# A change to a kernel

A Trainium2 kernel in raw Bass. Each change is traced through the code before it is run; then its result is given, and at the end why.

## The inputs

From the reference program:

~~~python
D_MODEL = 1024
BATCH = 1
SEQ = 256
DEPTH = 2
N_MIXERS = 2
N_NSA_LAYERS = (DEPTH + 1) // 2
N_HG_LAYERS = DEPTH // 2
EPS = 1e-6
ROPE_THETA = 10000.0
NSA_HEADS = 16
NSA_KV_GROUPS = 4
NSA_HPG = NSA_HEADS // NSA_KV_GROUPS
NSA_HEAD_DIM = D_MODEL // NSA_HEADS
NSA_Q_W = NSA_HEADS * NSA_HEAD_DIM
NSA_KV_W = NSA_KV_GROUPS * NSA_HEAD_DIM
NSA_IN = 2 * NSA_Q_W + 6 * NSA_KV_W + 3 * NSA_HEADS
CMP_BLOCK = 32
CMP_STRIDE = 16
CMP_HIDDEN = 4 * NSA_HEAD_DIM
SEL_BLOCK = 64
SEL_TOPK = 16
WINDOW = 512
NSA_QBLOCK = 128
HG_EXPAND = 128
HG_HEADS = D_MODEL // HG_EXPAND
HG_KDIM = HG_EXPAND
HG_VDIM = D_MODEL // HG_HEADS
HG_K_W = HG_HEADS * HG_KDIM
HG_V_W = HG_HEADS * HG_VDIM
HG_IN = 2 * HG_K_W + 2 * HG_V_W
HG_CHUNK = 64
kernel_name = "nsa_hgrn2_interleaved_hybrid"
_drawn_inputs = setup_inputs
def setup_inputs(seed: int = 0) -> dict:
    key = jax.random.key(seed)
    ks = jax.random.split(key, 16)
    nrm = lambda k, shape: jax.random.normal(k, shape, jnp.float32)
    w = lambda k, shape, fan_in: nrm(k, shape) * fan_in ** -0.5
    hd = NSA_HEAD_DIM
    return {
        "x": nrm(ks[0], (BATCH, SEQ, D_MODEL)),
        "norm_w": 1.0 + 0.01 * nrm(ks[1], (DEPTH, D_MODEL)),
        "nsa_w_in": w(ks[2], (N_NSA_LAYERS, D_MODEL, NSA_IN), D_MODEL),
        "nsa_pe_k": 0.02 * nrm(ks[3], (N_NSA_LAYERS, CMP_BLOCK, hd)),
        "nsa_pe_v": 0.02 * nrm(ks[4], (N_NSA_LAYERS, CMP_BLOCK, hd)),
        "nsa_wk1": w(ks[5], (N_NSA_LAYERS, CMP_BLOCK * hd, CMP_HIDDEN), CMP_BLOCK * hd),
        "nsa_wk2": w(ks[6], (N_NSA_LAYERS, CMP_HIDDEN, hd), CMP_HIDDEN),
        "nsa_wv1": w(ks[7], (N_NSA_LAYERS, CMP_BLOCK * hd, CMP_HIDDEN), CMP_BLOCK * hd),
        "nsa_wv2": w(ks[8], (N_NSA_LAYERS, CMP_HIDDEN, hd), CMP_HIDDEN),
        "nsa_w_out": w(ks[9], (N_NSA_LAYERS, NSA_Q_W, D_MODEL), NSA_Q_W),
        "hg_w_in": w(ks[10], (N_HG_LAYERS, D_MODEL, HG_IN), D_MODEL),
        "hg_lb_logits": 0.5 * nrm(ks[11], (DEPTH, HG_K_W)),
        "hg_norm": 1.0 + 0.01 * nrm(ks[12], (N_HG_LAYERS, HG_V_W)),
        "hg_w_out": w(ks[13], (N_HG_LAYERS, HG_V_W, D_MODEL), HG_V_W),
        "final_norm": 1.0 + 0.01 * nrm(ks[14], (D_MODEL,)),
    }
def setup_inputs(seed=0):
    import zlib
    import numpy as np
    out = dict(_drawn_inputs(seed))
    spreads = {}
    factors = {'norm_w': 6.819,
     'nsa_pe_k': 8.0,
     'nsa_pe_v': 32.893,
     'hg_norm': 60.462,
     'final_norm': 33.144}
    for name, (base, spread) in spreads.items():
        noise = np.random.default_rng([zlib.crc32(name.encode()), seed]).standard_normal(out[name].shape)
        drawn = base * np.exp(spread * noise) if base else spread * noise
        out[name] = __import__('jax').numpy.asarray(drawn.astype(out[name].dtype))
    for name, factor in factors.items():
        out[name] = (out[name] * factor).astype(out[name].dtype)
    return out
~~~

## The kernel

This version passes the check below. Parts that the changes do not touch are left out, as marked.

~~~python
from contextlib import ExitStack
import numpy as np
import concourse.bass as bass
from concourse import mybir
P = 128
D = 1024
S = 256
KT = D // P
TT = S // P
UW = 512
H, G, R, HD = 16, 4, 4, 64
CB, CS, NC, NP_ = 32, 16, 15, 32
CH = 256
HH = 8
EPS = 1e-6
NEG = -1e30
NQ = 4
IDLE = (5, 1)
LEVELS = [1, 2, 4, 8, 16, 32, 64]
F32 = mybir.dt.float32
FR = mybir.dt.float32r
BF16 = mybir.dt.bfloat16
U8 = mybir.dt.uint8
ALU = mybir.AluOpType
ACT = mybir.ActivationFunctionType
AX = mybir.AxisListType
NSA_Q, NSA_KC, NSA_KS, NSA_KW, NSA_GL, NSA_Z = 0, 1024, 1536, 2048, 2560, 2608
UNITS = [("nsa", NSA_KS), ("nsa", NSA_KC), ("nsa", NSA_KW), ("nsa", NSA_Q), ("nsa", NSA_Q + UW),
# ... lines 29 to 31 left out
U_KS, U_KC, U_KW, U_Q0, U_Q1, U_Z0, U_Z1, U_O0, U_O1 = range(9)
V_V0, V_V1, V_F0, V_Q0, V_F1, V_Q1, V_Z0, V_Z1, V_O0, V_O1 = range(9, 19)
NRAW = 2
NS = 3
ITEMS = [(0, gp, 2 * gp + g2, rp, None) for gp in range(2) for rp in range(2) for g2 in range(2)]
ITEMS += [(1, gp, 2 * gp + g2, rp, b) for gp in range(2) for rp in range(2) for b in range(2)
          for g2 in range(2)]
NI = len(ITEMS)
NPAIR = NI // 2
JOBS = [(i, gp) for i in range(2) for gp in range(2)]
PAIR_JOB = [JOBS.index(ITEMS[2 * m][:2]) for m in range(NPAIR)]
JOB_LAST = [max(m for m in range(NPAIR) if PAIR_JOB[m] == j) for j in range(4)]
Z_ORDER = [(V_Z0, 0), (V_Z1, 0), (V_Z0, 1), (V_Z1, 1)]
STEPS_L = ["diag"] + LEVELS
BEFORE = (3, 3, 2, 0, 0, 0, 5, 0, 3)
AMONG = (13, 15, 16, 21, 22, 23)
ACT_TURNS = (6, 8, 9, 10, 12, 14, 16, 17, 18, 19, 20, 21)
def schedule():
    out = []
    def add(*step, banks=()):
        out.append((step, tuple(banks)))
    def pa(u, t, bank, slices=range(4)):
        for sl in slices:
            add("pa", u, t, sl, banks=(bank,))
    def pb(u, m2, bank, slices=range(4)):
        for sl in slices:
            add("pb", u, m2, sl, banks=(bank,))
    def stage(j):
        for half in range(2):
            add("stage", j, half, banks=(4 + half,))
# ... lines 62 to 70 left out
    pa(U_KS, 1, 3)
    pb(U_KC, 0, 0, range(0, 3))
    add("rs", banks=(6,))
    pb(U_KC, 0, 0, range(3, 4))
    pb(U_KC, 1, 1)
    stage(0)
    add("cmp1", 0, banks=(6,))
# ... lines 78 to 94 left out
    pa(U_Q1, 1, 1)
    z = [(u, m2, sl) for u in (U_Z0, U_Z1) for m2 in range(2) for sl in range(4)]
    fill = [(("pb",) + s, 2 + s[1]) for s in z]
    fill += [(("pa", u, 0, sl), 2 + (u - U_O0)) for u in (U_O0, U_O1) for sl in range(4)]
    def filler(n):
        for _ in range(n):
            if fill:
                step, bank = fill.pop(0)
                add(*step, banks=(bank,))
    filler(BEFORE[0])
    stage(6)
# ... lines 106 to 110 left out
    filler(BEFORE[3])
    add("scT", 0, banks=(7,))
    add("sc", 1, banks=(7,))
    filler(BEFORE[4])
    add("s", 0, banks=(4,))
    add("s", 1, banks=(5,))
    filler(BEFORE[5])
    add("scT", 1, banks=(7,))
    filler(BEFORE[6])
    add("pcT", 0, banks=(7,))
    add("s", 2, banks=(6,))
    filler(BEFORE[7])
    add("pcT", 1, banks=(1,))
    filler(BEFORE[8])
    for n in range(NI):
        add("pt", n, banks=(7,))
        if n + NS < NI:
            add("s", n + NS, banks=(4 + n % NS,))
        if n >= 2:
            m = n // 2 - 1
            add("pv", m, n % 2, banks=(PAIR_JOB[m] % 2,))
        filler(AMONG.count(n))
    for c2 in range(2):
        add("pv", NPAIR - 1, c2, banks=(PAIR_JOB[NPAIR - 1] % 2,))
    filler(len(fill))
    pa(U_O0, 1, 4)
    pa(U_O1, 1, 5, range(0, 2))
    add("hT", 1, 0, 0, banks=(0,))
    add("hT", 1, 0, 1, banks=(1,))
    pa(U_O1, 1, 5, range(2, 4))
    pa(V_V0, 0, 2)
    pa(V_V1, 0, 3, range(0, 2))
    add("hT", 1, 1, 0, banks=(6,))
    add("hT", 1, 1, 1, banks=(7,))
    pa(V_V1, 0, 3, range(2, 4))
    pa(V_V0, 1, 0)
    pa(V_V1, 1, 1)
    for hh, (uf, uq) in enumerate(((V_F0, V_Q0), (V_F1, V_Q1))):
        pb(uf, 0, 2)
        pb(uf, 1, 3)
        pb(uq, 0, 0)
        pb(uq, 1, 1)
    zs = [(("pa", u, t, sl), 2 * (u - V_Z0) + t) for u, t in Z_ORDER for sl in range(4)]
    slot = 0
    for lv in range(len(STEPS_L)):
        for hh in range(2):
            for c in range(TT):
                add("lev", lv, hh, c, banks=(4 + 2 * hh + c,))
            if slot % 4 != 3:
                step, bank = zs.pop(0)
                add(*step, banks=(bank,))
            slot += 1
    for hh in range(2):
        add("cross", hh, banks=(4 + 2 * hh,))
        if hh == 0:
            step, bank = zs.pop(0)
            add(*step, banks=(bank,))
    for hh in range(2):
        add("o", 0, hh, banks=(hh,))
    for step, bank in zs:
        add(*step, banks=(bank,))
    for q in range(2):
        add("yT", 0, q, banks=(4 + q,))
    for hh in range(2):
        add("o", 1, hh, banks=(2 + hh,))
    pa(V_O0, 0, 0)
    pa(V_O1, 0, 1, range(0, 2))
    for q in range(2):
        add("yT", 1, q, banks=(6 + q,))
    pa(V_O1, 0, 1, range(2, 4))
    pa(V_O0, 1, 2)
    pa(V_O1, 1, 3)
    return out
def bank_key(step):
    if step[0] in ("pa", "pb"):
        return step[:3]
    if step[0] == "pv":
        return ("pv", PAIR_JOB[step[1]])
    return step
SCHEDULE = schedule()
def bank_uses():
    uses, filled, last = {}, [0] * 8, {}
    open_ = {}
    for n, (step, banks) in enumerate(SCHEDULE):
        for b in banks:
            key = bank_key(step)
            if key not in uses:
                uses[key] = (b, filled[b])
                filled[b] += 1
            assert uses[key][0] == b and (b not in open_ or open_[b] == key or filled[b] == uses[key][1] + 1), step
            assert filled[b] == uses[key][1] + 1, step
            open_[b] = key
            last[key] = n
    return uses, last
USES, LAST = bank_uses()
UNIT_FIRST, UNIT_LAST = {}, {}
for _n, (_step, _) in enumerate(SCHEDULE):
    if _step[0] in ("pa", "pb"):
        UNIT_FIRST.setdefault(_step[1], _n)
        UNIT_LAST[_step[1]] = _n
def split_places():
    places, before = ({}, {}), 0
    for u in range(2, len(UNITS)):
        free, used = UNIT_LAST[u - 2], UNIT_FIRST[u]
        for q in range(NQ):
            before = n = max(before, min(used - 1, free + SPREAD[u][q]))
            assert n < used
            places[0].setdefault(n, []).append((u, q))
            places[1].setdefault(min(used - 1, n + LAG), []).append((u, q))
    return places
FIRST_ORDER = (("w", 0), ("h", 0), ("h", 1), ("w", 1), ("h", 2), ("h", 3), ("w", 2), ("w", 3), ("h", 4), ("h", 5), ("w", 4),
               ("h", 6), ("h", 7), ("w", 5), ("w", 6), ("w", 7))
def split_count(u, kk):
    return kk + 1 if u == 0 else KT + NQ * (u - 1) + kk // 2 + 1
SPREAD = {U_KW: (3, 3, 4, 5), U_Q0: (0, 2, 3, 3), U_Q1: (3, 3, 8, 13), U_Z0: (0, 6, 7, 7),
          U_Z1: (1, 2, 4, 11), U_O0: (12, 18, 32, 39), U_O1: (32, 38, 46, 54), V_V0: (0, 0, 0, 2),
          V_V1: (0, 0, 1, 1), V_F0: (0, 0, 0, 0), V_Q0: (0, 0, 1, 3), V_F1: (0, 4, 4, 5),
          V_Q1: (1, 2, 2, 4), V_Z0: (0, 0, 2, 3), V_Z1: (3, 4, 11, 23), V_O0: (0, 3, 5, 8),
          V_O1: (4, 5, 5, 6)}
GATED_LAG = 2
LAG = 2
SPLIT_HI_AT, SPLIT_LO_AT = split_places()
def program(nc, t_in, out):
    with ExitStack() as ctx:
        def sb(name, shape, dt=F32, scope=ctx):
            return scope.enter_context(nc.sbuf_tensor(name, shape, dt))
        raw = sb("raw", [P, NRAW, KT, UW])
        w_hi = sb("w_hi", [P, 2, KT, UW], FR)
        w_lo = sb("w_lo", [P, 2, KT, UW], FR)
        x = sb("x_res", [P, TT, D])
        h_hi = sb("h_hi", [P, KT, S], FR)
        h_lo = sb("h_lo", [P, KT, S], FR)
        g_row = sb("g_row", [P, D])
        g_cols = sb("g_cols", [P, KT])
        ident = sb("ident", [P, P])
        ident_r = sb("ident_r", [P, P], FR)
        fold = sb("fold", [P, HD])
        ident_b = sb("ident_b", [P, P], BF16)
        tri_b = sb("tri_b", [P, P], BF16)
        rope = sb("rope", [P, 4, TT, HD])
        rope_c = sb("rope_c", [P, 2, HD])
        c_mask = sb("c_mask", [P, TT, NP_])
        c_valid = sb("c_valid", [P, TT])
        l_mask = sb("l_mask", [P, len(LEVELS), P], U8)
        pe_t = sb("pe_t", [P, 2, CS])
        w2 = sb("w2", [P, 2, 2, HD])
        lbl = sb("lbl", [P, 2, HH])
        lb = sb("lb", [P, 6, HH])
        stat = sb("stat", [P, 3, 5, TT])
        eps_t = sb("eps_t", [P, 1])
        nmax = sb("nmax", [P, NI, 4])
        rsum = sb("rsum", [P, NI, 4])
        rrec = sb("rrec", [P, NI, 4])
        scl = sb("scl", [P, NI, 4])
        gate = sb("gate", [P, TT, 48])
# ... lines 266 to 309 left out
        attn = sb("attn", [P, TT, HH, P], F32, hg)
        l_land = attn[:].rearrange("p t h q -> p (t h q)")[:, 0:len(LEVELS) * P]
        attx = sb("attx", [P, HH, P], F32, hg)
        v_hg = sb("v_hg", [P, TT, D], F32, hg)
# ... lines 314 to 317 left out
        bank = [ctx.enter_context(nc.psum_tensor(f"bank{b}", [P, 512], F32)) for b in range(8)]
        def sem(name):
            return ctx.enter_context(nc.semaphore(name))
# ... lines 321 to 380 left out
        q_f = sem("q_f")
        qa_up = sem("qa_up")
        kb_up = sem("kb_up")
        ft_up = sem("ft_up")
        z_g = sem("z_g")
# ... lines 386 to 392 left out
        def wait_full(eng, key):
            b, k = USES[key]
            eng.wait_ge(filled[b], k + 1)
        def wait_taken(eng, key):
            b, k = USES[key]
            eng.wait_ge(drained[b], k + 1)
        def taken(key):
            return drained[USES[key][0]]
        def bk(key):
            return bank[USES[key][0]]
        def wait_residual(eng, u, t):
            wait_taken(eng, ("pa", u, t))
            wait_taken(eng, ("pa", u + 1, t))
        def wait_unit_used(eng, u):
            wait_full(eng, bank_key(SCHEDULE[UNIT_LAST[u]][0]))
        def wait_pv(eng, it):
            m = it // 2
            if m == JOB_LAST[PAIR_JOB[m]]:
                wait_full(eng, ("pv", PAIR_JOB[m]))
            else:
                eng.wait_ge(pv_done, m + 1 - sum(j < m for j in JOB_LAST))
        def bc(ap, n, at):
            shape = list(ap.shape)
            return ap.unsqueeze(at).broadcast_to(shape[:at] + [n] + shape[at:])
        def level_totals(s, hh):
            hs = slice(4 * hh, 4 * hh + 4)
            if s == 1:
                return fg[:, hs]
            at = S - 2 * S // s
            return ft[:, hs, at:at + S // s]
        def skipped(lv):
            return LEVELS[lv - 1] if lv and LEVELS[lv - 1] >= 16 else 0
        def totals(s, hh):
            return level_totals(s, hh).rearrange("p h (b u) -> p h b u", u=2)
        def scale_item(pool, it):
            pool.wait_ge(scale_d, it + 1)
            nb = 4 if ITEMS[it][0] == 0 else 2
            v = lambda ap: ap.rearrange("p (a b) -> p a b", a=nb)
            pb_ = prob[:, it % (NS + 1)]
            nc.gpsimd.tensor_tensor(v(pb_), v(pb_), bc(scl[:, it, 0:nb], 512 // nb, 2),
                                    ALU.mult).then_inc(scaled, 1)
        def split_parts(u, q):
            if u not in (U_Z0, U_Z1):
                sl = slice(2 * q, 2 * q + 2)
                return [(w_hi[:, u % 2, sl], raw[:, u % NRAW, sl], w_lo[:, u % 2, sl])]
            tile = lambda w, kk: w[:, u % 2, kk].rearrange("p (r g d) -> p r g d", r=R, d=HD)
            return [(tile(w_hi, kk), raw[:, u % NRAW, kk].rearrange("p (g r d) -> p r g d", r=R, d=HD), tile(w_lo, kk))
                    for kk in (2 * q, 2 * q + 1)]
        CONST_LOADS = [(rope_c[:], t_in["c_rope_c"]), (c_mask[:], t_in["c_mask"]),
# ... lines 442 to 445 left out
        N_CONST = len(CONST_LOADS)
        STAGE = [(U_KS, 0), (U_KS, 1), (U_KW, 0), (U_KW, 1), (U_Q0, 0), (U_Q0, 1), (U_Q1, 0), (U_Q1, 1)]
        block = ctx.enter_context(nc.Block())
        def load_w1(eng, kv):
            w = t_in["w1" + kv].rearrange("(a j d) h -> a d j h", a=2, d=HD)
            for a in range(2):
                eng.dma_start(w1[a * HD:(a + 1) * HD], w[a]).then_inc(w1_in["kv".index(kv)], 16)
        @block.sync
        def _(sp):
            sp.dma_start(x[:, 0], t_in["x"][0:P, :]).then_inc(x_in[0], 16)
            for u, (kind, col) in enumerate(UNITS):
                if u == 1:
                    sp.dma_start(rope[:], t_in["c_rope"]).then_inc(rope_in, 16)
# ... lines 459 to 489 left out
        def raw_count(u):
            return 16 * sum(4 if UNITS[m][0] == "nsa_out" else 2 for m in range(u % NRAW, u + 1, NRAW) if m >= NRAW)
        @block.tensor
        def _(pe):
            def mm(o, lhsT, rhs, start, stop):
                return nc.tensor.matmul(o, lhsT, rhs, start=start, stop=stop, skip_group_check=True)
            def parts(u, kk):
                pe.wait_ge(lo_done, split_count(u, kk))
            def act_ready(L, t, u):
                if u in (U_O0, U_O1):
                    pe.wait_ge(y_lo, 2 * t + 2)
                elif u in (V_O0, V_O1):
                    for q in range(2):
                        wait_taken(pe, ("yT", t, q))
                else:
                    for q in range(2 if L else 4):
                        wait_taken(pe, ("hT", L, t, q))
            for n, (step, banks) in enumerate(SCHEDULE):
                kind = step[0]
                key = bank_key(step)
                if kind == "idle":
                    if step[1] == 0:
                        pe.wait_ge(rp_zero, 1)
                    for _ in range(IDLE[step[1]]):
                        mm(bank[0][:, 0:S], rp[:, 0, 0:P], rp[:, 0, 0:S], True, True)
                    continue
                b, k = USES[key]
                ps = bank[b]
                first = not any(bank_key(s) == key for s, _ in SCHEDULE[:n])
                last_of_bank = LAST[key] == n
# ... lines 520 to 541 left out
                elif kind == "pa" and step[1] == 0:
                    _, u, t, sl = step
                    two = (2 * sl, 2 * sl + 1)
                    hi = [h_hi[:, kk, t * P:(t + 1) * P] for kk in two]
                    for j, kk in enumerate(two):
                        pe.wait_ge(hi_done, split_count(u, kk))
                        pe.wait_ge(h0_hi, KT * t + kk + 1)
                        mm(ps[:], hi[j], w_hi[:, u, kk], kk == 0, False)
                    for j, kk in enumerate(two):
                        parts(u, kk)
                        mm(ps[:], hi[j], w_lo[:, u, kk], False, False)
                        wait_taken(pe, ("hT", 0, t, kk // 2))
                        m = mm(ps[:], h_lo[:, kk, t * P:(t + 1) * P], w_hi[:, u, kk], False, kk == KT - 1)
                elif kind == "pa":
                    _, u, t, sl = step
                    if sl == 0:
                        act_ready(0 if u <= U_O1 else 1, t, u)
                    for kk in (2 * sl, 2 * sl + 1):
                        parts(u, kk)
                        hi = h_hi[:, kk, t * P:(t + 1) * P]
                        mm(ps[:], hi, w_hi[:, u % 2, kk], kk == 0, False)
                        mm(ps[:], hi, w_lo[:, u % 2, kk], False, False)
                        m = mm(ps[:], h_lo[:, kk, t * P:(t + 1) * P], w_hi[:, u % 2, kk], False, kk == KT - 1)
                elif kind == "pb":
                    _, u, m2, sl = step
                    if m2 == 0 and sl == 0:
                        for t in range(TT):
                            act_ready(0 if u <= U_O1 else 1, t, u)
                    j = 2 * m2 + sl // 2
                    for kk in range(4 * (sl % 2), 4 * (sl % 2) + 4):
                        parts(u, kk)
                        o = ps[:, (j % 2) * S:(j % 2 + 1) * S]
# ... lines 574 to 584 left out
                elif kind == "cmp1":
                    kv = step[1]
                    wait_taken(pe, ("pb", U_KC, kv))
                    pe.wait_ge(flat_zero, 1)
                    pe.wait_ge(w1_in[kv], 32)
# ... lines 590 to 648 left out
                            keys = k2[:, part, :, g, 0:P] if i == 0 else k2[:, part, br, g]
                            mm(ps[:, r2 * S:(r2 + 1) * S], q2[:, h, i * P:(i + 1) * P], keys, r2 == 0 and part == 0, False)
                    if i == 0:
                        m = mm(ps[:], ident_b[:], bc(tri_b[:], 4, 1), False, True)
                    else:
                        m = mm(ps[:].rearrange("p (r k q) -> p r k q", r=2, k=2)[:, :, 1], ident_b[:], bc(tri_b[:], 2, 1), False, True)
                elif kind == "pt":
                    it = step[1]
                    pe.wait_ge(scaled, it + 1)
                    for c in range(4):
                        m = nc.tensor.transpose(ps[:, c * P:(c + 1) * P], prob[:, it % (NS + 1), c * P:(c + 1) * P], ident[:])
                elif kind == "pv":
                    pair = (2 * step[1], 2 * step[1] + 1)
                    i, gp = ITEMS[pair[0]][:2]
                    if first:
                        wait_taken(pe, ("cmp2", 1))
                        wait_taken(pe, ("pcT", i))
                        mm(ps[:], vc_bd[:, gp], p_ct[:, i], True, False)
                    if step[2] == 0:
                        for it in pair:
                            wait_taken(pe, ("pt", it))
                    c2 = step[2]
                    for it in pair:
                        _, _, g, rp_, br = ITEMS[it]
                        vb, kt = (c2, 0) if i == 0 else (br, c2)
                        o = ps[(g % 2) * HD:(g % 2 + 1) * HD, rp_ * S:(rp_ + 1) * S].rearrange("p (r q) -> p r q", r=2)
                        probs = prob_t[:, it % 4].rearrange("p (r c q) -> p c r q", r=2, c=2)[:, c2]
                        m = mm(o, v_tok[:, kt, vb, g], probs, False, last_of_bank)
                elif kind == "lev":
                    _, lv, hh, c = step
                    if lv == 0:
                        for m2 in range(2):
                            wait_taken(pe, ("pb", (V_Q0, V_Q1)[hh], m2))
                        pe.wait_ge(k_lin, hh + 1)
                    elif lv == 1:
                        pe.wait_ge(q_f, hh + 1)
                    else:
                        pe.wait_ge(qa_up, 2 * (lv - 2) + hh + 1)
                        pe.wait_ge(kb_up, 2 * (lv - 2) + hh + 1)
                    for j in range(4):
                        h = 4 * hh + j
                        s = skipped(lv)
                        m = mm(ps[0:P - s, j * P + s:(j + 1) * P], kb[:, h, c * P:(c + 1) * P - s], qa[:, h, c * P + s:(c + 1) * P],
                               True, True)
                elif kind == "cross":
                    hh = step[1]
                    lv = len(STEPS_L)
                    pe.wait_ge(qa_up, 2 * (lv - 2) + hh + 1)
                    pe.wait_ge(kb_up, 2 * (lv - 2) + hh + 1)
                    for j in range(4):
                        h = 4 * hh + j
                        m = mm(ps[:, j * P:(j + 1) * P], kb[:, h, 0:P], qa[:, h, P:2 * P], j == 0, j == 3)
                elif kind == "o":
                    _, c, hh = step
                    wait_taken(pe, ("lev", len(STEPS_L) - 1, hh, c))
                    if c == 1:
                        wait_taken(pe, ("cross", hh))
                    for j in range(4):
                        h = 4 * hh + j
                        o = ps[:, j * P:(j + 1) * P]
                        m = mm(o, attn[:, c, h], v_hg[:, c, h * P:(h + 1) * P], j == 0, c == 0 and j == 3)
                        if c == 1:
                            m = mm(o, attx[:, h], v_hg[:, 0, h * P:(h + 1) * P], False, j == 3)
                elif kind == "yT":
                    _, c, q = step
                    pe.wait_ge(o_norm, 2 * c + q + 1)
                    for j in range(4):
                        col = (4 * q + j) * P
                        m = nc.tensor.transpose(ps[:, j * P:(j + 1) * P], y_hg[:, c, col:col + P], ident[:])
                if last_of_bank:
                    m.then_inc(filled[b], 1)
                elif kind == "pv" and step[2] == 1:
                    m.then_inc(pv_done, 1)
        HI_KEYS = [step for step, _ in SCHEDULE if step[0] == "yT" or step[:2] == ("hT", 1)]
        def squares(act, norm, t):
            unused = stg[:, 0].rearrange("p c q -> p (c q)") if norm == 0 else xn_1 if (norm, t) == (1, 0) else junk[:]
            nc.scalar.activation(unused, x[:, t], ACT.Square, accum_out=stat[:, norm, 0, t:t + 1]).then_inc(sumsq, 1)
            act.wait_ge(sumsq, TT * norm + t + 1)
            act.wait_ge(eps_set, 1)
            nc.scalar.activation(stat[:, norm, 1, t:t + 1], stat[:, norm, 0, t:t + 1], ACT.Sqrt,
                                 scale=1.0 / D, bias=eps_t[:]).then_inc(root, 1)
        @block.scalar
        def _(act):
            def split_hi(u, quarters=range(NQ)):
                if u >= 2:
                    wait_unit_used(act, u - 2)
                if u >= NRAW:
                    act.wait_ge(raw_in[u % NRAW], raw_count(u))
                for q in quarters:
                    if u == 1:
                        act.wait_ge(second_in[q // 2], 16)
                    for dst, src, _ in split_parts(u, q):
                        m = nc.scalar.activation(dst, src, ACT.Copy)
                    m.then_inc(hi_done, 1)
            def h0_hi_part(t, kk):
                wait_full(act, ("hT", 0, t, kk // 2))
                ps = bk(("hT", 0, t, kk // 2))
                nc.scalar.activation(h_hi[:, kk, t * P:(t + 1) * P], ps[:, kk % 2 * P:(kk % 2 + 1) * P], ACT.Copy,
                                     scale=g_cols[:, kk:kk + 1]).then_inc(h0_hi, 1)
# ... lines 748 to 751 left out
            wait_taken(act, ("gc",))
            for n, (step, _) in enumerate(SCHEDULE):
                kind, key = step[0], bank_key(step)
                if LAST.get(key) == n:
# ... lines 756 to 841 left out
                    elif kind == "s":
# ... lines 843 to 852 left out
                        m.then_inc(taken(key), 1)
                    elif kind == "pb" and step[1] in (U_Z0, U_Z1):
                        u, m2 = step[1], step[2]
                        act.wait_ge(z_scaled, 2 * (u - U_Z0) + m2 + 1)
                        r0 = 4 * (u - U_Z0) + 2 * m2
                        z_rows = lambda r: zT[:, r:r + 2].rearrange("p k s -> p (k s)")
                        held = u == U_Z1 and m2 == 0
                        nc.scalar.activation(z_rows(r0), ps[:], ACT.Copy if held else ACT.Silu).then_inc(taken(key), 1)
                        if u == U_Z1 and m2 == 1:
                            wait_taken(act, ("pb", U_Z1, 0))
                            nc.scalar.activation(z_rows(r0 - 2), z_rows(r0 - 2), ACT.Silu).then_inc(z_silu, 1)
                    elif kind == "pa" and step[1] in (V_V0, V_V1):
                        u, t = step[1], step[2]
                        wait_full(act, key)
                        nc.scalar.activation(v_hg[:, t, (u - V_V0) * UW:(u - V_V0 + 1) * UW], ps[:], ACT.Copy).then_inc(taken(key), 1)
                    elif kind == "pb" and step[1] in (V_F0, V_F1, V_Q0, V_Q1):
                        u, m2 = step[1], step[2]
                        is_f = u in (V_F0, V_F1)
                        h0 = 4 * (u in (V_F1, V_Q1)) + 2 * m2
                        wait_full(act, key)
                        nc.scalar.activation((fg if is_f else qa)[:, h0:h0 + 2], ps[:].rearrange("p (k s) -> p k s", k=2),
                                             ACT.Sigmoid if is_f else ACT.Silu).then_inc(taken(key), 1)
                    elif kind == "pa" and step[1] in (V_Z0, V_Z1):
                        u, t = step[1], step[2]
                        wait_full(act, key)
                        nc.scalar.activation(z_hg[:, t, (u - V_Z0) * UW:(u - V_Z0 + 1) * UW], ps[:], ACT.Silu).then_inc(taken(key), 1)
                    elif kind == "o":
                        _, c, hh = step
# ... lines 881 to 887 left out
                    elif kind == "pv":
# ... lines 889 to 891 left out
                        nc.scalar.activation(h_hi[half], zT[half], ACT.Copy).then_inc(y_hi, 1)
                    if key == ("pb", U_KC, 1):
                        act.wait_ge(wg_in, 16)
                        nc.scalar.activation(wg_hi[:], wg[:], ACT.Copy).then_inc(wg_hi_d, 1)
                        act.wait_ge(const_in, 16 * N_CONST)
                        nc.scalar.activation(tri_b[:], tri, ACT.Copy).then_inc(idents, 1)
                    if key == ("pb", V_F0, 0):
                        act.wait_ge(levels_in, 16)
                        nc.scalar.activation(l_mask[:].rearrange("p l q -> p (l q)"), l_land, ACT.Copy).then_inc(masks_cast, 1)
# ... lines 901 to 904 left out
                    if key == ("pa", U_O1, 1):
                        act.wait_ge(root, TT + 1)
                        wait_residual(act, U_O0, 1)
                        squares(act, 1, 1)
                    if kind == "pa" and step[1] == V_O0:
                        t = step[2]
                        wait_taken(act, key)
# ... lines 912 to 925 left out
        def _(dve):
            steps = [0]
            def step_(ins):
                ins.then_inc(vec_step, 1)
                steps[0] += 1
            def settled():
                dve.wait_ge(vec_step, steps[0])
            V = nc.vector
            def split_lo(u, quarters=range(NQ)):
                for q in quarters:
                    dve.wait_ge(hi_done, split_count(u, 2 * q))
                    for hi, src, lo in split_parts(u, q):
                        m = V.tensor_tensor(lo, src, hi.bitcast(F32), ALU.subtract)
                    m.then_inc(lo_done, 1)
            def gated_lo(job):
                i, gp = JOBS[job]
                half = (slice(None), slice(4 * gp, 4 * gp + 4), slice(i * P, (i + 1) * P))
                dve.wait_ge(y_hi, job + 1)
                V.tensor_tensor(h_lo[half], zT[half], h_hi[half].bitcast(F32), ALU.subtract).then_inc(y_lo, 1)
            def norm(nrm, t, dst, g_n, sig):
                dve.wait_ge(root, TT * nrm + t + 1)
                V.reciprocal(stat[:, nrm, 2, t:t + 1], stat[:, nrm, 1, t:t + 1]).then_inc(rstd, 1)
                dve.wait_ge(rstd, TT * nrm + t + 1)
                dve.wait_ge(g_in[g_n], 16)
                V.scalar_tensor_tensor(dst, x[:, t], stat[:, nrm, 2, t:t + 1], g_row[:], ALU.mult, ALU.mult).then_inc(sig, 1)
# ... lines 951 to 972 left out
            def h0_lo_part(t, kk):
                hk = ("hT", 0, t, kk // 2)
                dve.wait_ge(h0_hi, KT * t + kk // 2 * 2 + 2)
                part = (slice(None), kk, slice(t * P, (t + 1) * P))
                m = V.scalar_tensor_tensor(h_lo[part], bk(hk)[:, kk % 2 * P:(kk % 2 + 1) * P], g_cols[:, kk:kk + 1],
                                           h_hi[part].bitcast(F32), ALU.mult, ALU.subtract)
                if kk % 2:
                    m.then_inc(taken(hk), 1)
            def rstd_diag(t):
                dve.wait_ge(root, t + 1)
                V.reciprocal(stat[:, 0, 2, t:t + 1], stat[:, 0, 1, t:t + 1]).then_inc(rstd, 1)
                dve.wait_ge(rstd, t + 1)
                dve.wait_ge(ident_in, 16)
                V.tensor_scalar(diag[:, t], ident[:], stat[:, 0, 2, t:t + 1], None, ALU.mult).then_inc(diag_set, 1)
            for n, (step, _) in enumerate(SCHEDULE):
                kind, key = step[0], bank_key(step)
                if LAST.get(key) == n:
# ... lines 990 to 1013 left out
                    elif kind == "pa" and step[1] in (U_KS, U_KW, U_Q0, U_Q1):
# ... lines 1015 to 1038 left out
                        else:
                            V.scalar_tensor_tensor(b_[:, :, hf:HD], xin[:, :, 0:hf], rs, bc(si[:, hf:HD], nh, 1), ALU.mult,
                                                   ALU.mult).then_inc(taken(key), 1)
                    elif key[0:2] == ("pb", U_KC):
                        kv = step[2]
                        wait_full(dve, key)
# ... lines 1045 to 1061 left out
                    elif kind == "gl":
                        wait_full(dve, key)
                        V.tensor_tensor(ps[0:48, 0:S], ps[0:48, 0:S], rs_row[0:48], ALU.mult).then_inc(gl_scaled, 1)
                    elif kind == "pb" and step[1] in (U_Z0, U_Z1):
                        wait_full(dve, key)
                        both = ps[:].rearrange("p (j s) -> p j s", j=2)
# ... lines 1068 to 1141 left out
                    elif kind == "pv":
# ... lines 1143 to 1146 left out
                        dve.wait_ge(z_silu, 1)
                        for m2 in range(2):
                            wait_taken(dve, ("pb", U_Z1, m2))
                        V.tensor_tensor(zT[half], ps[:].rearrange("p (k s) -> p k s", k=4), zT[half], ALU.mult).then_inc(taken(key), 1)
                        if job == 3:
                            gated_lo(job)
                    elif kind == "pa" and step[1] in (U_O0, U_O1, V_O0, V_O1):
                        u, t = step[1], step[2]
                        c = (u - (U_O0 if u <= U_O1 else V_O0)) * UW
                        wait_full(dve, key)
                        V.tensor_tensor(x[:, t, c:c + UW], x[:, t, c:c + UW], ps[:], ALU.add).then_inc(taken(key), 1)
                        if u in (V_O0, V_O1):
                            wait_taken(dve, key)
                            dve.wait_ge(g_in[3], 16)
                            V.tensor_tensor(y_hg[:, t, c:c + UW], x[:, t, c:c + UW], g_row[:, c:c + UW], ALU.mult).then_inc(x_g, 1)
                        if u == V_O1:
                            dve.wait_ge(root, TT * 2 + t + 1)
                            V.reciprocal(stat[:, 2, 2, t:t + 1], stat[:, 2, 1, t:t + 1]).then_inc(rstd, 1)
                            dve.wait_ge(rstd, TT * 2 + t + 1)
                            dve.wait_ge(x_g, 2 * t + 2)
                            for half in (y_hg[:, t, 0:UW], y_hg[:, t, UW:D]):
                                V.tensor_scalar(half, half, stat[:, 2, 2, t:t + 1], None, ALU.mult).then_inc(done_row, 1)
                    elif kind == "pb" and step[1] in (V_F0, V_F1) and step[2] == 1:
                        hh = int(step[1] == V_F1)
                        for m2 in range(2):
                            wait_taken(dve, ("pb", step[1], m2))
                        for h in range(4 * hh, 4 * hh + 4):
                            m = V.tensor_scalar(fg[:, h], fg[:, h], lb[:, 5, h:h + 1], lb[:, 4, h:h + 1], ALU.mult, ALU.add)
                        m.then_inc(f_lin, 1)
                        dve.wait_ge(f_lin, hh + 1)
                        V.tensor_scalar(kb[:, 4 * hh:4 * hh + 4], fg[:, 4 * hh:4 * hh + 4], -1.0, 1.0, ALU.mult, ALU.add).then_inc(k_lin, 1)
                    elif kind == "lev":
                        _, lv, hh, c = step
                        dst = attn[:, c, 4 * hh:4 * hh + 4]
                        src = ps[:].rearrange("p (h t) -> p h t", h=4)
                        wait_full(dve, key)
                        if lv == 0:
                            dve.wait_ge(masks_cast, 1)
                            V.tensor_tensor(dst, src, bc(ident[:], 4, 1), ALU.mult).then_inc(taken(key), 1)
                        else:
                            s = LEVELS[lv - 1]
                            keys = slice(0, P - skipped(lv))
                            cut = lambda ap: ap.rearrange("p h (b u s) -> p h b u s", u=2, s=s)[:, :, :, 1]
                            V.copy_predicated(cut(dst[keys]), cut(bc(l_mask[:, lv - 1], 4, 1)[keys]), cut(src[keys])).then_inc(taken(key), 1)
                        if c == 1:
                            hs = slice(4 * hh, 4 * hh + 4)
                            if lv == 0:
                                V.tensor_tensor(qa[:, hs], qa[:, hs], fg[:, hs], ALU.mult).then_inc(q_f, 1)
                            else:
                                half = qa[:, hs].rearrange("p h (b u s) -> p h b u s", u=2, s=s)[:, :, :, 1]
                                if lv == 1:
                                    dve.wait_ge(q_f, hh + 1)
                                else:
                                    dve.wait_ge(qa_up, 2 * (lv - 2) + hh + 1)
                                    dve.wait_ge(ft_up, 7 * hh + lv - 1)
                                V.tensor_tensor(half, half, bc(totals(s, hh)[:, :, :, 0], s, 3), ALU.mult).then_inc(qa_up, 1)
                    elif kind == "cross":
                        hh = step[1]
                        wait_full(dve, key)
                        V.tensor_copy(attx[:, 4 * hh:4 * hh + 4], ps[:].rearrange("p (h t) -> p h t", h=4)).then_inc(taken(key), 1)
                    elif kind == "o":
                        _, c, hh = step
                        o = 2 * c + hh
                        ys = y_hg[:, c, hh * UW:(hh + 1) * UW]
                        sq = fg[:].rearrange("p h s -> p (h s)")[:, o * 512:(o + 1) * 512]
                        dve.wait_ge(o_sq, o + 1)
                        V.tensor_reduce(ostat[:, c, 0, 4 * hh:4 * hh + 4], sq.rearrange("p (h v) -> p h v", h=4), AX.X, ALU.add).then_inc(o_sum, 1)
                        dve.wait_ge(z_g, Z_ORDER.index((V_Z0 + hh, c)) + 1)
                        V.tensor_tensor(ys, ps[:], z_hg[:, c, hh * UW:(hh + 1) * UW], ALU.mult).then_inc(taken(key), 1)
                        if hh == 1:
                            dve.wait_ge(o_root, c + 1)
                            V.reciprocal(ostat[:, c, 2], ostat[:, c, 1]).then_inc(o_rstd, 1)
                            dve.wait_ge(o_rstd, c + 1)
                            for half in range(2):
                                wait_taken(dve, ("o", c, half))
                                y4 = y_hg[:, c, half * UW:(half + 1) * UW].rearrange("p (h v) -> p h v", h=4)
                                V.tensor_tensor(y4, y4, bc(ostat[:, c, 2, 4 * half:4 * half + 4], P, 2), ALU.mult).then_inc(o_norm, 1)
                    if key == ("pa", U_O1, 0):
                        norm(1, 0, xn_1, 2, normed)
                    if key == ("pa", U_O1, 1):
                        norm(1, 1, y_hg[:, 1], 2, normed)
                for job in range(3):
                    if n == LAST[("pv", job)] + GATED_LAG:
                        gated_lo(job)
                for u, q in SPLIT_LO_AT.get(n, []):
                    split_lo(u, [q])
        @block.gpsimd
        def _(pool):
            GP = nc.gpsimd
            row = lambda ap: ap.unsqueeze(0).broadcast_to([P, D])
            GP.memset(hidT[:], 0.0).then_inc(zeros, 1)
            GP.memset(kc_pad[:].bitcast(F32), 0.0).then_inc(zeros, 1)
            GP.memset(vc_bd[:], 0.0).then_inc(zeros, 1)
            for n, (step, _) in enumerate(SCHEDULE):
                kind, key = step[0], bank_key(step)
                if LAST.get(key) == n:
                    if kind == "pa" and step[1] in (U_KS, U_KW, U_Q0, U_Q1):
# ... lines 1244 to 1247 left out
                        if is_k:
                            pool.wait_ge(r_ab, j + 1)
                        else:
                            wait_taken(pool, key)
                        if j:
                            pool.wait_ge(r_lo, j)
                        GP.tensor_tensor(rp[:, 2, 0:w], rp[:, 0, 0:w], rp[:, 1, 0:w], ALU.add).then_inc(r_sum, 1)
                        pool.wait_ge(r_hi, j + 1)
                        if is_k:
                            v = lambda ap: ap.rearrange("p g (u d) -> p g u d", u=2)
                            GP.tensor_tensor(v(stg[:, j % 2, 4:8]), bc(rp[:, 2, 0:w].rearrange("p (g d) -> p g d", d=HD), 2, 2),
                                             v(stg[:, j % 2, 0:4]).bitcast(F32), ALU.subtract).then_inc(r_lo, 1)
                        else:
                            GP.tensor_tensor(stg[:, j % 2, :, HD:P], rp[:, 2].rearrange("p (h d) -> p h d", d=HD),
                                             stg[:, j % 2, :, 0:HD].bitcast(F32), ALU.subtract).then_inc(r_lo, 1)
                    elif kind == "pt":
                        it = step[1]
                        if it == 0:
                            for first in range(NS):
                                scale_item(pool, first)
                        if it + NS < NI:
                            scale_item(pool, it + NS)
                        if it + NS == NI - 1:
                            pool.wait_ge(z_scaled, 4)
                            pool.dma_start(g_row[:], row(t_in["norm_w"][1])).then_inc(g_in[2], 16)
                    elif kind == "pb" and step[1] in (V_F0, V_F1) and step[2] == 1:
                        hh = int(step[1] == V_F1)
                        pool.wait_ge(f_lin, hh + 1)
                        for lv, s in enumerate(LEVELS):
                            if lv:
                                pool.wait_ge(ft_up, 7 * hh + lv)
                            tt = totals(s, hh)
                            GP.tensor_tensor(level_totals(2 * s, hh), tt[:, :, :, 0], tt[:, :, :, 1], ALU.mult).then_inc(ft_up, 1)
                    elif kind == "lev" and step[1] >= 1 and step[3] == 1:
                        _, lv, hh, c = step
                        s = LEVELS[lv - 1]
                        wait_full(pool, key)
                        if lv == 1:
                            pool.wait_ge(k_lin, hh + 1)
                            pool.wait_ge(f_lin, hh + 1)
                        else:
                            pool.wait_ge(kb_up, 2 * (lv - 2) + hh + 1)
                            pool.wait_ge(ft_up, 7 * hh + lv - 1)
                        half = kb[:, 4 * hh:4 * hh + 4].rearrange("p h (b u s) -> p h b u s", u=2, s=s)[:, :, :, 0]
                        GP.tensor_tensor(half, half, bc(totals(s, hh)[:, :, :, 1], s, 3), ALU.mult).then_inc(kb_up, 1)
                    elif kind == "pa" and step[1] in (V_Z0, V_Z1):
                        u, t = step[1], step[2]
                        wait_taken(pool, key)
                        pool.wait_ge(g_in[1], 16)
                        zs = z_hg[:, t, (u - V_Z0) * UW:(u - V_Z0 + 1) * UW]
                        GP.tensor_tensor(zs, zs, g_row[:, (u - V_Z0) * UW:(u - V_Z0 + 1) * UW], ALU.mult).then_inc(z_g, 1)
                        if u == V_Z1 and t == 1:
                            pool.wait_ge(z_g, 4)
                            pool.dma_start(g_row[:], row(t_in["final_norm"])).then_inc(g_in[3], 16)
                    if key == ("hT", 1, 1, 1):
                        wait_full(pool, key)
                        pool.wait_ge(normed, TT)
                        pool.dma_start(l_land, t_in["c_levels"].rearrange("p l q -> p (l q)")).then_inc(levels_in, 16)
                        pool.dma_start(g_row[:], row(t_in["hg_norm"])).then_inc(g_in[1], 16)
def shape_constants():
    f = np.float32
    half = HD // 2
    inv = (f(10000.0) ** (-np.arange(half, dtype=f) / f(half))).astype(f)
    def table(pos, scale):
        ang = pos.astype(f)[:, None] * inv[None, :]
        co, si = np.cos(ang), np.sin(ang)
        return np.concatenate([co, co], 1) * f(scale), np.concatenate([-si, si], 1) * f(scale)
    pos = np.arange(S)
    q, k = table(pos, HD ** -0.5), table(pos, 1.0)
    rope = np.stack([q[0], q[1], k[0], k[1]]).astype(f)
    rope = rope.reshape(4, TT, P, HD).transpose(2, 0, 1, 3)
    end = np.arange(NP_) * CS + CB - 1
    c = table(end, 1.0)
    rope_c = np.tile(np.stack(c, 1), (G, 1, 1)).astype(f)
    seen = (end[None, :] <= pos[:, None]) & (np.arange(NP_) < NC)[None, :]
    c_mask = np.where(seen, 0.0, NEG).astype(f).reshape(TT, P, NP_).transpose(1, 0, 2)
    c_valid = seen.any(1).astype(f).reshape(TT, P).T
    a = np.arange(P)
    tri = np.where(a[None, :] <= a[:, None], 0.0, NEG).astype(f)
# ... lines 1327 to 1330 left out
def kernel(x, norm_w, nsa_w_in, nsa_pe_k, nsa_pe_v, nsa_wk1, nsa_wk2, nsa_wv1, nsa_wv2, nsa_w_out,
# ... lines 1332 to 1347 left out
    t_in = {k[3:]: nc.dram_tensor(k, v.shape, mybir.dt.from_np(v.dtype), kind="ExternalInput").ap() for k, v in arrays.items()}
    t_in["ident"] = t_in["c_ident"]
    out = nc.dram_tensor("out", (S, D), F32, kind="ExternalOutput").ap()
# ... lines 1351 to 1354 left out
~~~

## The check

Each version is built for the chip and then run in the instruction-level simulator with its race detector on. The run must end, and the outputs must be finite and agree with the reference within bounds. A version can fail by a data race, a semaphore race, a deadlock, NaN or inf, wrong values, a read of memory that it has not written, or a refusal by the build. The simulator fills memory that was never written with NaN and refuses most reads of bytes that still belong to an earlier tile.

## Change 1, to the kernel above

~~~diff
--- before.py
+++ after.py
@@ -145,21 +145,24 @@
     pa(V_V1, 0, 3, range(2, 4))
     pa(V_V0, 1, 0)
     pa(V_V1, 1, 1)
-    for hh, (uf, uq) in enumerate(((V_F0, V_Q0), (V_F1, V_Q1))):
-        pb(uf, 0, 2)
-        pb(uf, 1, 3)
-        pb(uq, 0, 0)
-        pb(uq, 1, 1)
+    for m2 in range(2):
+        pb(V_F0, m2, 2 + m2)
+    for m2 in range(2):
+        pb(V_Q0, m2, m2)
     zs = [(("pa", u, t, sl), 2 * (u - V_Z0) + t) for u, t in Z_ORDER for sl in range(4)]
-    slot = 0
-    for lv in range(len(STEPS_L)):
-        for hh in range(2):
+    under = ([(("pb", V_F1, m2, sl), 2 + m2) for m2 in range(2) for sl in range(4)]
+             + [(("pb", V_Q1, m2, sl), m2) for m2 in range(2) for sl in range(4)],
+             zs[:14])
+    for hh in range(2):
+        done = 0
+        for lv in range(len(STEPS_L)):
+            for n in range((lv + 1) * len(under[hh]) // len(STEPS_L) - done):
+                step, bank = under[hh][done]
+                add(*step, banks=(bank,))
+                done += 1
             for c in range(TT):
                 add("lev", lv, hh, c, banks=(4 + 2 * hh + c,))
-            if slot % 4 != 3:
-                step, bank = zs.pop(0)
-                add(*step, banks=(bank,))
-            slot += 1
+    zs = zs[14:]
     for hh in range(2):
         add("cross", hh, banks=(4 + 2 * hh,))
         if hh == 0:
@@ -224,8 +227,8 @@
     return kk + 1 if u == 0 else KT + NQ * (u - 1) + kk // 2 + 1
 SPREAD = {U_KW: (3, 3, 4, 5), U_Q0: (0, 2, 3, 3), U_Q1: (3, 3, 8, 13), U_Z0: (0, 6, 7, 7),
           U_Z1: (1, 2, 4, 11), U_O0: (12, 18, 32, 39), U_O1: (32, 38, 46, 54), V_V0: (0, 0, 0, 2),
-          V_V1: (0, 0, 1, 1), V_F0: (0, 0, 0, 0), V_Q0: (0, 0, 1, 3), V_F1: (0, 4, 4, 5),
-          V_Q1: (1, 2, 2, 4), V_Z0: (0, 0, 2, 3), V_Z1: (3, 4, 11, 23), V_O0: (0, 3, 5, 8),
+          V_V1: (0, 0, 1, 1), V_F0: (0, 0, 0, 0), V_Q0: (0, 0, 1, 3), V_F1: (0, 2, 4, 5),
+          V_Q1: (1, 3, 5, 7), V_Z0: (2, 5, 8, 11), V_Z1: (2, 5, 8, 11), V_O0: (0, 3, 5, 8),
           V_O1: (4, 5, 5, 6)}
 GATED_LAG = 2
 LAG = 2
~~~

### Trace

**Step 1. Hunks in order.**
- Hunk 1a, `schedule()`: the `V_F0, V_Q0, V_F1, V_Q1` block becomes `V_F0` on banks 2 and 3, then `V_Q0` on banks 0 and 1.
- Hunk 1b: `under[0]` holds the 16 slices of `V_F1` (banks 2, 3) and `V_Q1` (banks 0, 1). `under[1]` is `zs[:14]`.
- Hunk 1c: the `lev` loops turn from level-outer, half-inner into half-outer, level-inner. The keys `("lev", lv, hh, c)` stay on banks `4 + 2 * hh + c`. Semaphores counted along this order are `qa_up`, `kb_up`, `ft_up`, `q_f`, `k_lin` and `f_lin`.
- Hunk 1d: `zs = zs[14:]` leaves two slices for the tail.
- Hunk 2, `SPREAD`: new offsets for `V_F1, V_Q1, V_Z0, V_Z1`, which move the splits of `raw` into `w_hi`/`w_lo`.

**Step 2. Does the schedule still import?** Number the first `V_F0` slice 0. `V_F0` fills 0 to 7 and `V_Q0` 8 to 15. For half 0, `(lv + 1) * 16 // 8 - done` is 2 at every level, so level lv has slices at 16+4lv and 17+4lv and levs at 18+4lv and 19+4lv. `V_F1` takes 16, 17, 20, 21, 24, 25, 28, 29, and `V_Q1` takes 32 to 45. Half 1 has cumulative counts 1, 3, 5, 7, 8, 10, 12, 14, and its last lev is 77. The tail is cross 78, z 79, cross 80, `o` 81 and 82, z 83, and `V_O0` from 88.

On banks 0 to 3 each key finishes before the next key of its bank starts. The last two z slices are `V_Z1` t=1 on bank 3, while `o` 0 takes banks 0 and 1. The asserts in `bank_uses` hold.

**Step 3. Does `assert n < used` in `split_places` hold?**
- `V_F1`: free 7, used 16, places 7, 9, 11, 12.
- `V_Q1`: free 15, used 32, places 16, 18, 20, 22.
- `V_Z0`: free 29, used 48, places 31, 34, 37, 40.
- `V_Z1`: free 45, first used at 56, places 47, 50, 53, then min(55, 56) = 55.
- `V_O0`: free 71, used 88, places 71, 74, 76, 79.
- `V_O1`: free 83, used 92, places 87, 88, 88, 89.

All lie below `used` and never step back, so nothing stops the build here.

**Step 4. Are the counts that depend on `hh` alone still met?** `k_lin`, `f_lin` and `q_f` wait for `hh + 1`, and each half still signals once, half 0 first. `V_F1` m2=1 ends at 29, so VectorE raises `f_lin` and `k_lin` to 2 there. `ft_up` gets seven increments from half 0, then seven from half 1. Its waits use `7 * hh + lv - 1`, or `7 * hh + lv` in the GpSimd loop that raises it, and both are half-major. These fit the new order.

**Step 5. Do `qa_up` counts fit the new order?** The waits use `2 * (lv - 2) + hh + 1`, which numbers increments as (lv 1, hh 0), (lv 1, hh 1), (lv 2, hh 0), and so on. The sole incrementer is VectorE in the branch `if c == 1`, `lv >= 1`: `V.tensor_tensor(half, half, ...).then_inc(qa_up, 1)`, once per (lv, hh).

Half 0 by hand:
- lv 0, levs 18 and 19: only `q_f` is raised, to 1.
- lv 1, levs 22 and 23: TensorE waits `q_f >= 1`, which is met. VectorE waits the same and raises `qa_up` to 1.
- lv 2, levs 26 and 27: TensorE waits `qa_up >= 1`, met. VectorE waits `qa_up >= 1` and `ft_up >= 1`, met, and raises it to 2.
- lv 3, levs 30 and 31: TensorE executes `pe.wait_ge(qa_up, 2 * (lv - 2) + hh + 1)` = 3. The value is 2.

**Step 6. Can any other increment supply the third count?** In the old order, (lv 2, hh 0) was increment 3, because (lv 1, hh 1) had been number 2. Now (lv 1, hh 1) belongs to schedule entry 54, behind the waiting entry 30. VectorE's next `qa_up` increment is at entry 31. It needs `wait_full(dve, key)` for `("lev", 3, 0, 1)`, a matmul TensorE has not issued. Even if it were issued, VectorE has its own `dve.wait_ge(qa_up, 3)` before the increment that would make 3. Both queues stop, and each engine runs one in-order stream, so neither can reach half 1.

**Step 7. Is `kb_up` the same?** GpSimd raises it for lv 1 (to 1) and lv 2 (to 2) of half 0. Between them and lv 3 it does the half-1 `ft_up` products at entry 29. These need `f_lin >= 2`, reached by VectorE from `V_F1`, whose split places 7 to 12 precede the stall. At entry 31 it waits `wait_full` for the lv 3 key, then `kb_up >= 3` with the value 2. TensorE also waits `kb_up >= 3`. This is a second, independent cycle.

**Step 8. Could something fail before entry 30?** The new overlap is ScalarE writing `fg[:, 4:8]` from `V_F1` while half 0 works on heads 0 to 3: different columns. `kb[:, 4:8]` written by VectorE at 29 is likewise apart from the `kb[:, 0:4]` that TensorE and GpSimd use. The `V_F1` split writes `w_hi[:, 1]` only after `wait_unit_used(act, u - 2)`, the last `V_F0` slice. The first mask use waits `masks_cast`, set by ScalarE at `("pb", V_F0, 0)`, entry 3. PSUM banks 2 and 3 are refilled for `V_F1`; the line where TensorE waits for `drained` is left out, but it is keyed per bank use in the unchanged code, and the counters come from `USES`, which follow the new schedule. No earlier fault shows.

**Step 9. Hunk 1d and the tail.** `cross` waits for `2 * (8 - 2) + hh + 1` = 13 or 14, matching 14 increments in total. Only the intermediate counts break, and execution never gets this far.

**Step 10. Weighing.** The build's asserts should pass, and the race-prone overlaps up to entry 29 use separate heads or guarded slots. At level 3 of half 0, `qa_up` and `kb_up` stand at 2 against waits of 3, and every supplier of the third increment is behind those waits on every schedule. The forecast is a deadlock of TensorE, VectorE and GpSimd.

Verdict before the run: it deadlocks (chance of passing: 2 in 100).

### Result

The version deadlocked.

~~~text
DeadlockException: Deadlock detected!
simulate(): machine quiescent with 8 timeline(s) still parked — deadlock:
  Core 0: DVE waits for PE, PE waits for DVE.
  Core 0: DVE is stuck at I-4215 (CopyPredicated, kernel.py:1193): filled4 (Sem131) is 22 and must be >= 23. PE I-2299 (Matmult, kernel.py:498) would add 1, but comes 4 instructions after I-2295, where PE is stuck; 6 more instructions would add to it.
  Core 0: PE is stuck at I-2295 (EventSemaphore, just before kernel.py:498): qa_up (Sem185) is 2 and must be >= 3. DVE I-4220 (TensorTensor, kernel.py:1205) would add 1, but comes 3 instructions after I-4215, where DVE is stuck; 11 more instructions would add to it.
  Core 0: SP is stuck at I-122 (DMACopy, kernel.py:486): lo_done (Sem122) is 64 and must be >= 68. DVE I-4222 (TensorTensor, kernel.py:941) would add 1, but comes 4 instructions after I-4215, where DVE is stuck; 15 more instructions would add to it.
  Core 0: PL is stuck at I-4546 (EventSemaphore, just before kernel.py:1295): filled5 (Sem132) is 22 and must be >= 23. PE I-2306 (Matmult, kernel.py:498) would add 1, but comes 9 instructions after I-2295, where PE is stuck; 5 more instructions would add to it.
  Core 0: ACT is stuck at I-3511 (Activation, kernel.py:876): filled0 (Sem127) is 8 and must be >= 9. PE I-2389 (Matmult, kernel.py:498) would add 1, but comes 70 instructions after I-2295, where PE is stuck; 3 more instructions would add to it.
~~~

## Trying a fix

Steps 5 to 7 found this: `pe` at I-2295 sees `qa_up` at 2 against 3, while `dve` at I-4215 needs `filled4` at 23. A repair must number `qa_up` and `kb_up` half-major, `7 * hh + lv - 1`, in every wait, keeping the new order; `cross` then needs 7 and 14.

~~~diff
--- before.py
+++ after.py
@@ -687,6 +687,6 @@
                         pe.wait_ge(q_f, hh + 1)
                     else:
-                        pe.wait_ge(qa_up, 2 * (lv - 2) + hh + 1)
-                        pe.wait_ge(kb_up, 2 * (lv - 2) + hh + 1)
+                        pe.wait_ge(qa_up, 7 * hh + lv - 1)
+                        pe.wait_ge(kb_up, 7 * hh + lv - 1)
                     for j in range(4):
                         h = 4 * hh + j
@@ -697,6 +697,6 @@
                     hh = step[1]
                     lv = len(STEPS_L)
-                    pe.wait_ge(qa_up, 2 * (lv - 2) + hh + 1)
-                    pe.wait_ge(kb_up, 2 * (lv - 2) + hh + 1)
+                    pe.wait_ge(qa_up, 7 * hh + lv - 1)
+                    pe.wait_ge(kb_up, 7 * hh + lv - 1)
                     for j in range(4):
                         h = 4 * hh + j
@@ -1201,5 +1201,5 @@
                                     dve.wait_ge(q_f, hh + 1)
                                 else:
-                                    dve.wait_ge(qa_up, 2 * (lv - 2) + hh + 1)
+                                    dve.wait_ge(qa_up, 7 * hh + lv - 1)
                                     dve.wait_ge(ft_up, 7 * hh + lv - 1)
                                 V.tensor_tensor(half, half, bc(totals(s, hh)[:, :, :, 0], s, 3), ALU.mult).then_inc(qa_up, 1)
@@ -1290,5 +1290,5 @@
                             pool.wait_ge(f_lin, hh + 1)
                         else:
-                            pool.wait_ge(kb_up, 2 * (lv - 2) + hh + 1)
+                            pool.wait_ge(kb_up, 7 * hh + lv - 1)
                             pool.wait_ge(ft_up, 7 * hh + lv - 1)
                         half = kb[:, 4 * hh:4 * hh + 4].rearrange("p h (b u s) -> p h b u s", u=2, s=s)[:, :, :, 0]
~~~

Each half raises both counters seven times, so level `lv` of half `hh` needs exactly `7 * hh + lv - 1`, already supplied by the previous level of that half. The later half's increments come from the same engine in order. The remaining risk is a fault the deadlock hid: the splits of `V_Z0` and `V_Z1`, or a wait in the left-out `o` and `yT` lines. The printed banks and head slices stay apart, so a pass is likely. Chance of passing: 88 in 100.

The patched version passed the check.

The pass confirms the half-major thresholds in this simulator, at every printed `qa_up` and `kb_up` wait together; no single hunk was tested alone, and the patched version was not run on a chip. The try's "must" and "in every wait" are too strict: separate counters for each half would also repair the order, and the `cross` waits for 13 and 14 come after all 14 increments in the new schedule, so they could be met unchanged. The patch cures the fault: each wait names the increment of the level before in its own half. It adds no order beyond that and gives up no part of the new schedule. The printed code shows no other place to mend.

## Why change 1 failed

The deciding rule comes from the code: a wait on a shared counter must ask for a count that includes its supplier's increment and that can be reached, in the order in which the increments are issued, without any increment that lies behind the wait. Before the change the level-outer nesting issued (lv 1, hh 1) as number 2 and (lv 2, hh 0) as number 3, which is what `2 * (lv - 2) + hh + 1` encodes. In the new order the old waits for 3 at level 3 of half 0 can never be satisfied, so a chip would hang too (not run). The Trainium skill's page on debugging hangs lists unsatisfiable semaphore waits as a usual cause.

The trace in hindsight. Steps 5 and 6 decided the case and hold. The recount agrees: levs 30 and 31 for level 3 of half 0, entry 54 for `(lv 1, hh 1)`, and split places 7, 9, 11, 12 for `V_F1`.

Step 7's second cycle, on `kb_up`, follows from the code; the message shows GpSimd parked on `filled5`, before its own `kb_up` wait. The patched version changes those waits as well. Step 8 left TensorE's `drained` wait open because its line is left out; the pass settles that for the simulator only.

To carry over. When a loop nest that raises a shared counting semaphore is reordered, recompute every wait threshold from the new increment order, trip by trip. A formula such as `2 * (lv - 2) + hh + 1` encodes the old nesting even where the total stays the same.
